# A change to a kernel

A Trainium2 kernel in raw Bass. Each change is traced through the code before it is run; then its result is given, and at the end why.

## The inputs

From the reference program:

~~~python
D_MODEL = 1024
BATCH = 1
SEQ = 512
DEPTH = 1
CONV_CH = D_MODEL
CONV_WIDTH = 31
HEAD_DIM = 64
N_Q_HEADS = 16
N_KV_HEADS = 2
GROUP = N_Q_HEADS // N_KV_HEADS
ATTN_W = N_Q_HEADS * HEAD_DIM
KV_W = N_KV_HEADS * HEAD_DIM
WINDOW = 128
BLOCK = 128
ROPE_THETA = 10000.0
PEER_HEADS = 8
N_KEYS = 128
N_EXPERTS = N_KEYS * N_KEYS
PEER_DKEY = 256
PEER_DHALF = PEER_DKEY // 2
PEER_TOPK = 16
PEER_CHUNK = 128
IN_COLS = 2 * CONV_CH + ATTN_W + 2 * KV_W + 2 * D_MODEL
EPS = 1e-6
NEG = -1e30
PLE_DIM = 256
D_FF = 2816
GLA_HEADS = 4
GLA_DK = 128
GLA_DV = 256
GLA_LOWRANK = 16
GLA_TAU = 16.0
GLA_CHUNK = 64
DSA_HEADS = 8
DSA_LATENT = 128
IDX_HEADS = 8
IDX_DIM = 64
TOPK_MAX = 256
Q_BLOCK = 128
REL_BUCKETS = 32
REL_MAX_DIST = 128
D_IN = sum(IN_SIZES)
_drawn_inputs = setup_inputs
def setup_inputs(seed=0):
    out = dict(first_inputs(seed))
    for name, value in second_inputs(seed + 1).items():
        if name != "x":
            out[name + "_2"] = value
    return out
def setup_inputs(seed=0):
    import zlib
    import numpy as np
    out = dict(_drawn_inputs(seed))
    spreads = {}
    factors = {'norm1_g': 4.358,
     'b_in': 5.183,
     'conv_b': 5.337,
     'conv_ln_g': 4.688,
     'conv_ln_b': 8.0,
     'attn_sinks': 8.0,
     'norm2_g': 5.932,
     'gla_alpha_b_2': 4.569,
     'gla_out_norm_2': 3.973,
     'ckv_norm_2': 6.699,
     'ffn2_norm_2': 3.331,
     'ple_norm_2': 6.674}
    for name, (base, spread) in spreads.items():
        noise = np.random.default_rng([zlib.crc32(name.encode()), seed]).standard_normal(out[name].shape)
        drawn = base * np.exp(spread * noise) if base else spread * noise
        out[name] = __import__('jax').numpy.asarray(drawn.astype(out[name].dtype))
    for name, factor in factors.items():
        out[name] = (out[name] * factor).astype(out[name].dtype)
    return out
~~~

## The kernel

This version passes the check below. Parts that the changes do not touch are left out, as marked.

~~~python
from contextlib import ExitStack
import numpy as np
import concourse.bass as bass
from concourse import mybir
F32 = mybir.dt.float32
BF16 = mybir.dt.bfloat16
F32R = mybir.dt.float32r
I32 = mybir.dt.int32
U32 = mybir.dt.uint32
ALU = mybir.AluOpType
ACT = mybir.ActivationFunctionType
AX = mybir.AxisListType
P = 128
S = 512
D = 1024
KT = D // P
NB = S // P
TAPS = 31
HEADS, HD = 16, 64
PH, NKEY, TOPK = 8, 128, 16
NQ = 8
JQ = NKEY // NQ
FT = 2816 // P
# ... lines 24 to 43 left out
START = {}
SLOTS = 0
for _name, _k in STREAM:
    START[_name] = SLOTS
# ... lines 48 to 55 left out
_n = 0
# ... lines 57 to 62 left out
class Signal:
    def __init__(self, nc, ctx, name):
        self.sem = ctx.enter_context(nc.semaphore(name))
# ... lines 66 to 70 left out
    def plan(self, k):
        base = self.n
        self.n += k
        return base
    def wait(self, e, value):
        e.wait_ge(self.sem, value + self.first)
def build(nc, a, out, stop=99, start=0):
    ctx = ExitStack()
    queues = {"pe": [], "act": [], "dve": [], "pool": [], "sp": []}
    def on(engine):
        def put(f):
            queues[engine].append(f)
            return f
        return put
    def sb(c, name, shape, dt=F32):
        return c.enter_context(nc.sbuf_tensor(name, shape, dt))
    def two_names(c, plain, rounded, shape):
        with ExitStack() as first:
            one = sb(first, plain, shape)
# ... lines 90 to 93 left out
    def sig(name):
        if name not in signals:
            signals[name] = Signal(nc, ctx, "s_" + name)
        return signals[name]
# ... lines 98 to 105 left out
    X = sb(ctx, "x_res", [P, KT, S])
    H, Hh = two_names(ctx, "h_norm", "h_norm_hi", [P, KT, S])
    ring = sb(ctx, "ring", [P, RING, D])
    cst = sb(ctx, "cst", [P, NCOLS])
# ... lines 110 to 115 stand in the diff
    rot = sq[:, SQ["rot"]:SQ["rot"] + P]
    iota = sq[:, SQ["iota"]:SQ["iota"] + P]
    def c_(name, i=0):
        return cst[:, COL[name] + i:COL[name] + i + 1]
    def cd(name, i):
        return col(cst, i + COL[name])
    arrive = [ctx.enter_context(nc.semaphore(f"s_slot{r}")) for r in range(RING)]
    slot_done = sig("slot_done")
    s_const = sig("const").by_dma()
    evac_act = sig("evac_act")
    evac_dve = sig("evac_dve")
    phase = sig("phase")
    on("act")(lambda e: e.sem_inc(evac_act.sem, 4))
    on("dve")(lambda e: e.sem_inc(evac_dve.sem, 4))
    evac_act.n = evac_dve.n = 4
# ... lines 131 to 134 left out
    slot_done.n = 0
    @on("sp")
    def _(e):
        e.dma_start(cst[:, :], a["cols"]).then_inc(s_const.sem, 16)
        e.dma_start(X[:, :, :], a["xT"].rearrange("(k p) s -> p k s", p=P)).then_inc(s_const.sem, 16)
# ... lines 140 to 142 left out
        with e.Fori(1, total // RING) as i:
            for r in range(RING):
                slot_done.wait(e, (i - 1) * RING + r + 1)
                e.dma_start(ring[:, r, :], a["stream"][i * RING + r]).then_inc(arrive[r], 16)
        for n in range(total // RING * RING, total):
            slot_done.wait(e, n - RING + 1)
# ... lines 149 to 151 left out
    def held(e):
        e.sem_inc(s_held.sem, 1)
# ... lines 154 to 164 left out
    def use_slot(e, n0, i, per, r):
        n = n0 + r
        e.wait_ge(arrive[n % RING], i * (16 * per // RING) + 16 * (n // RING + 1))
        return ring[:, n % RING, :]
    def tiles_of(slot):
        return slot.rearrange("p (k c) -> p k c", k=KT)
    s_hi, s_lo = sig("slot_hi"), sig("slot_lo")
    class Split:
# ... lines 173 to 177 left out
        def hi(self, e, i, per, n):
            b = n % self.buffers
            e.wait_ge(arrive[n % RING], i * (16 * per // RING) + 16 * (n // RING + 1))
            slot_done.wait(e, i * per + (n - self.buffers + 1))
            e.activation(self.parts[:, b, 0, :], ring[:, n % RING, :], ACT.Copy)\
                .then_inc(s_hi.sem, 1)
        def lo(self, e, i, per, n):
# ... lines 185 to 187 left out
            e.tensor_tensor(self.parts[:, b, 1, :], ring[:, n % RING, :],
                            self.parts[:, b, 0, :].bitcast(F32), ALU.subtract).then_inc(s_lo.sem, 1)
        def use(self, e, i, per, n):
            s_lo.wait(e, i * per + (n + self.base + 1))
            return [tiles_of(self.parts[:, n % self.buffers, v, :]) for v in range(2)]
        def lows(self, first, count):
            @on("pool")
            def _(e):
                self.loop(e, self.lo, first, count)
# ... lines 197 to 202 left out
            for r in range(count):
                f(e, 0, 4, first + r)
    def product3(e, psum, w, k, x, start, stop):
# ... lines 206 to 222 stand in the diff
            for s, v in others:
                s.wait(e, v)
            for r in range(min(4, n)):
                one(e, 0, r)
            if n >= 8:
                with e.Fori(1, n // 4) as i:
# ... lines 229 to 235 stand in the diff
        def _(e):
# ... lines 237 to 261 stand in the diff
                if k >= 2:
                    s_sqmm.wait(e, b_mm + k - 1)
                elif b_mm:
                    s_sqmm.wait(e, b_mm)
                e.activation(norm_sq[:, k % 2, :], X[:, k, :], ACT.Square).then_inc(s_sq.sem, 1)
            s_sqmm.wait(e, b_mm + KT)
# ... lines 268 to 277 stand in the diff
                s_sq.wait(e, b_sq + k + 1)
                e.matmul(PS[:, bank, :], mean, norm_sq[:, k % 2, :], start=k == 0,
                         stop=k == KT - 1).then_inc(s_sqmm.sem, 1)
        @on("dve")
        def _(e):
# ... lines 283 to 303 stand in the diff
        want = s_h.n if last is None else last
        @on("sp")
        def _(e):
            if last is None:
                s_h.wait(e, want)
                src = H
            else:
                phase.wait(e, want)
                src = X
            e.dma_start(out.rearrange("(k p) s -> p k s", p=P), src[:, :, :]).then_inc(s_out.sem, 16)
            s_out.wait(e, 16)
        go = ctx.enter_context(nc.semaphore("s_go"))
# ... lines 316 to 327 left out
    def glu(name, pairs, tmp, act, func, value, first_wait, split=None, low=None):
        n0 = START[name]
# ... lines 330 to 338 left out
        def _(e):
            for s, v in others:
                s.wait(e, v)
            def one(e, i, r):
                for j in range(2):
# ... lines 344 to 346 left out
                    for k in range(KT):
                        if isinstance(i, int) and r == 0 and j == 0:
                            first_wait[0].wait(e, first_wait[1] + k + 1)
# ... lines 350 to 355 left out
                    m.then_inc(slot_done.sem, 1)
            loop(e, one)
        @on("act")
        def _(e):
            def one(e, i, r):
                if split:
                    split.hi(e, i, 4, n0 + 2 * r + 2)
                slot_done.wait(e, i * 4 + (n0 + 2 * r + 1))
                glu_done.wait(e, i * 2 + (b_done + r - 1))
                act(e, i * 2 + r, tmp[:, r, :], PS[:, 2 * r, :], func).then_inc(glu_gate.sem, 1)
                if split:
                    split.hi(e, i, 4, n0 + 2 * r + 3)
            loop(e, one)
        @on("dve")
        def _(e):
            def one(e, i, r):
                slot_done.wait(e, i * 4 + (n0 + 2 * r + 2))
                glu_gate.wait(e, i * 2 + (b_gate + r + 1))
                value(e, i * 2 + r, PS[:, 2 * r + 1, :], tmp[:, r, :]).then_inc(glu_done.sem, 1)
            loop(e, one)
# ... lines 376 to 380 left out
    def mixer1():
        m = ExitStack()
        U = sb(m, "conv_in", [P, KT, TAPS - 1 + S])
        Y = sb(m, "conv_out", [P, KT, S])
# ... lines 385 to 402 left out
        def _(e):
            e.dma_start(rb[:, :].bitcast(I32), a["positions"].partition_broadcast(P)).then_inc(s_in.sem, 16)
            e.dma_start(M[:, :, :], a["band_mask"]).then_inc(s_in.sem, 16)
            e.dma_start(sinks[:, :], a["sinks"].partition_broadcast(P)).then_inc(s_in.sem, 16)
            e.dma_start(bv[:, :], a["b_v"].partition_broadcast(P)).then_inc(s_in.sem, 16)
            s_const.wait(e, CONST_IN)
        s_zero = sig("m1_zero")
        @on("pool")
        def _(e):
            e.memset(U[:, :, 0:TAPS - 1], 0.0)
            e.memset(kz[:, :, :], 0.0)
# ... lines 414 to 420 stand in the diff
            s_in.wait(e, 64)
            e.tensor_scalar(ra[:, :], rb[:, :].bitcast(I32), c_("inv_freq"), None, ALU.mult)
            for shift, dst in ((0.0, sin), (0.25, cos)):
                e.drain()
                e.tensor_scalar(dst[:, :], ra[:, :], 1.0 / TWO_PI, shift, ALU.mult, ALU.add)
# ... lines 426 to 443 left out
        def _(e):
            for n, dst in enumerate((sin, cos)):
                s_ang.wait(e, n + 1)
                e.activation(dst[:, :], dst[:, :], ACT.Sin).then_inc(s_trig.sem, 1)
# ... lines 448 to 467 left out
        def _(e):
            evac_act.wait(e, e_act)
            for j in range(2):
# ... lines 471 to 473 left out
                mm.then_inc(slot_done.sem, 1)
# ... lines 475 to 479 left out
            mm.then_inc(slot_done.sem, 1)
            for j in range(2):
                evac_act.wait(e, e_act + j + 1)
                e.matmul(PS[:, 4 + j, :], rot, O[:, j, :], start=True, stop=True).then_inc(s_kr.sem, 1)
        @on("act")
        def _(e):
            for j in range(2):
                slot_done.wait(e, n_kv + j + 1)
                e.activation(O[:, j, :], PS[:, j, :], ACT.Identity, bias=c_("b_k", j))\
                    .then_inc(evac_act.sem, 1)
        @on("pool")
        def _(e):
            s_trig.wait(e, 2)
# ... lines 493 to 498 stand in the diff
            e.tensor_tensor(V[:, 1:, :], PS[:, 2, :].rearrange("p (n c) -> p n c", n=NB),
                            view(bv[:, :], [0, NB], [1, P]), ALU.add).then_inc(evac_dve.sem, 1)
            s_trig.wait(e, 2)
            for j in range(2):
# ... lines 503 to 506 left out
                e.drain()
                for half in range(2):
# ... lines 509 to 517 stand in the diff
                e.scalar_tensor_tensor(out=Y[:, c, :], in0=U[:, c, bass.ds(w, S)],
                                       scalar=cd("conv_w", w * KT + c), in1=Y[:, c, :],
                                       op0=ALU.mult, op1=ALU.add)
        n_g = START["gates"]
        g_base = evac_act.plan(16)
# ... lines 523 to 531 left out
        def _(e):
            evac_act.wait(e, q_in + 2)
            evac_dve.wait(e, e_dve + 1)
            s_kz.wait(e, 4)
            def gemm(it, b, j, t):
                w = tiles_of(use_slot(e, n_g, it, 4, 2 * b + j))
                evac_act.wait(e, t * 2 + (g_base + j))
                for k in range(KT):
                    mm = e.matmul(PS[:, 7, :], w[:, k, :], H[:, k, :], start=k == 0, stop=k == KT - 1)
                mm.then_inc(slot_done.sem, 1)
            def one(g, t, it, b):
# ... lines 543 to 555 left out
                for h in range(2):
                    s_ex.wait(e, t * 2 + (h + 1))
                    for c in range(2 * NB):
                        bank = (0 if h else 4) + c // 4
# ... lines 560 to 576 left out
        def _(e):
            s_kz.wait(e, 4)
            def one(g, t, it, b):
                s_qr.wait(e, t)
                e.tensor_tensor(ra[:, :], tile(Q, t), cos[:, :], ALU.mult).then_inc(s_aqc.sem, 1)
            tiles_loop(e, one)
        @on("dve")
        def _(e):
            def one(g, t, it, b):
# ... lines 586 to 590 left out
                e.tensor_tensor(qr[:, b, :], ra[:, :], rb[:, :], ALU.add).then_inc(s_qr.sem, 1)
                for h in range(2):
                    s_sc.wait(e, t * 2 + (h + 1))
                    mx, nm, ds = st[:, h, 0, :], st[:, h, 1, :], st[:, h, 2, :]
                    e.scalar_tensor_tensor(
# ... lines 596 to 598 left out
                        op0=ALU.mult, op1=ALU.add)
                    e.drain()
                    e.tensor_reduce(mx, Sb[:, h, :, :], AX.X, ALU.max)
                    e.drain()
                    e.tensor_scalar(nm, mx, col(sinks, t * 2 + h), -1.0, ALU.max, ALU.mult)
# ... lines 604 to 610 stand in the diff
                    e.reciprocal(st[:, h, 5, :], st[:, h, 5, :])
                    e.drain()
                    s_pv.wait(e, t * 2 + (h + 1))
                    if h == 0:
                        s_ot.wait(e, t)
                    e.tensor_tensor(osb[:, :, h * HD:(h + 1) * HD],
                                    PS[:, 3 if h else 6, 0:NB * HD]
                                    .rearrange("p (n c) -> p n c", n=NB),
# ... lines 619 to 625 stand in the diff
            def gate(t, j):
                slot_done.wait(e, t * 2 + (n_g + j + 1))
                e.activation(tile(G, t * 2 + j), PS[:, 7, :], ACT.Identity, bias=cd("b_gates", t * 2 + j))\
                    .then_inc(evac_act.sem, 1)
            def one(g, t, it, b):
# ... lines 631 to 638 left out
                for h in range(2):
                    s_tr.wait(e, t * 2 + (h + 1))
                    s_pv.wait(e, t * 2)
                    bank = 0 if h else 4
# ... lines 643 to 646 left out
                e.activation(tile(O, t), PS[:, 2, :], ACT.Copy).then_inc(s_oe.sem, 1)
# ... lines 648 to 650 left out
        def _(e):
            e.drain()
            with e.Fori(0, 2 * KT) as i:
                e.activation(tile(G, i), tile(G, i), ACT.Sigmoid).then_inc(s_sg.sem, 1)
# ... lines 655 to 660 left out
        def _(e):
            s_sg.wait(e, 2 * KT)
            with e.Fori(0, KT) as i:
                evac_act.wait(e, i + (ao + 1))
                e.tensor_tensor(tile(H, i), tile(H, i), tile(G, i + KT), ALU.mult).then_inc(s_ao.sem, 1)
# ... lines 666 to 668 left out
        def _(e):
            e.drain().then_inc(s_y.sem, 1)
            s_mu.wait(e, 1)
            for c in range(KT):
                e.tensor_tensor(Y[:, c, :], Y[:, c, :], PS[:, 5, :], ALU.subtract).then_inc(s_xc.sem, 1)
            s_lr.wait(e, 1)
            e.reciprocal(ra[:, :], ra[:, :])
            e.drain()
            for c in range(KT):
                e.scalar_tensor_tensor(out=Y[:, c, :], in0=Y[:, c, :], scalar=c_("ln_g", c),
                                       in1=ra[:, :], op0=ALU.mult, op1=ALU.mult).then_inc(s_ln.sem, 1)
        @on("pe")
        def _(e):
            s_y.wait(e, 1)
            for c in range(KT):
                mm = e.matmul(PS[:, 5, :], mean, Y[:, c, :], start=c == 0, stop=c == KT - 1)
            mm.then_inc(s_mu.sem, 1)
            for c in range(KT):
                s_lsq.wait(e, c + 1)
                e.matmul(PS[:, 6, :], mean, norm_sq[:, c % 2, :], start=c == 0, stop=c == KT - 1)\
                    .then_inc(s_lmm.sem, 1)
        @on("act")
        def _(e):
            for c in range(KT):
                s_xc.wait(e, c + 1)
                if c >= 2:
                    s_lmm.wait(e, c - 1)
                e.activation(norm_sq[:, c % 2, :], Y[:, c, :], ACT.Square).then_inc(s_lsq.sem, 1)
            s_lmm.wait(e, KT)
            e.activation(ra[:, :], PS[:, 6, :], ACT.Sqrt, bias=c_("eps")).then_inc(s_lr.sem, 1)
            for c in range(KT):
                s_ln.wait(e, c + 1)
                e.activation(Y[:, c, :], Y[:, c, :], ACT.Silu, bias=c_("ln_b", c)).then_inc(s_silu.sem, 1)
        pe_gemm("conv_out", KT, lambda k: Y[:, k, :], (s_silu, 0), free=evac_dve)
        merged = evac_dve.n
        def merge(e, t, bank):
            e.tensor_tensor(tile(G, t), bank, tile(G, t), ALU.mult)
            e.drain()
            s_ao.wait(e, t + 1)
# ... lines 708 to 714 stand in the diff
        m = ExitStack()
        low = sb(m, "peer_x_lo", [P, KT, S], F32R)
        A, A_lo = two_names(m, "experts", "experts_lo", [P, 2 * JQ, S])
        TT = sb(m, "picks_T", [P, 2, S])
        gate_row = norm_r
        split = Split(m, "peer_slots", START["peer_q_u0"], START["f1_in"] - START["peer_q_u0"], 2)
# ... lines 721 to 727 left out
        with ExitStack() as only_norm:
            normed = sb(only_norm, "normed", [P, 4, S])
# ... lines 730 to 737 left out
        s_keys = sig("peer_keys").by_dma()
        s_qe, s_psc, s_top, s_u = [sig("peer_" + x) for x in ("q_out", "scores", "top", "u_out")]
        on("act")(lambda e: e.dma_start(keysT[:, :, :], a["keysT"]).then_inc(s_keys.sem, 16))
# ... lines 741 to 747 stand in the diff
                    one(i, i * 2 + b, b)
        on("pe")(lambda e: (s_keys.wait(e, 16), s_h.wait(e, b_h + KT)))
        x = lambda k: (Hh[:, k, :], low[:, k, :])
        @on("pe")
        def _(e):
            def product(bank, w):
                for k in range(KT):
                    mm = product3(e, PS[:, bank, :], w, k, x(k), k == 0, k == KT - 1)
                mm.then_inc(slot_done.sem, 1)
            def one(i, h, b):
# ... lines 758 to 773 left out
        def _(e):
            def one(i, h, b):
                for c in range(2):
                    split.hi(e, i, 8, nq + 4 * b + c + 1)
                    slot_done.wait(e, i * 8 + (nq + 4 * b + c + 1))
                    s_psc.wait(e, h * 2)
                    e.activation(qh[:, c, :], PS[:, c, :], ACT.Copy).then_inc(s_qe.sem, 1)
                for r in range(2):
                    split.hi(e, i, 8, nq + 4 * b + 3 + r)
                    slot_done.wait(e, i * 8 + (nq + 4 * b + 3 + r))
                    e.activation(tile(A, h * 2 + r), PS[:, 4 + r, :], ACT.Gelu).then_inc(s_u.sem, 1)
            heads_loop(e, one)
        @on("dve")
        def _(e):
# ... lines 788 to 801 left out
            def one(i, h, b):
# ... lines 803 to 859 left out
        def _(e):
            s_gx.wait(e, 1)
            v = T[:, 2, :, :]
            e.activation(v, v, ACT.Exp).then_inc(s_ge.sem, 1)
        @on("pe")
        def _(e):
            s_tab.wait(e, 1)
            s_qe.wait(e, 2 * PH)
            for v in range(3):
                for n in range(NB):
                    mm = e.transpose(PS[:, v, n * P:(n + 1) * P], T[:, v, n, :], ident)
                mm.then_inc(s_tt.sem, 1)
        on("act")(lambda e: s_tt.wait(e, 3))
        sc.close()
        gp = sb(m, "gate_parts", [P, 3, S], BF16)
# ... lines 875 to 881 stand in the diff
        GROUPS = S // 16
        on("pe")(lambda e: e.sem_inc(s_wm.sem, 2))
        on("dve")(lambda e: e.sem_inc(s_g.sem, 2))
# ... lines 885 to 891 left out
        def slot_parts(e, n0, o, i, r):
            s_lo.wait(e, o * 64 + i * 4 + (n0 + r + split.base + 1))
            return [split.parts[:, (n0 + r) % 2, v, :] for v in range(2)]
        def u_slot(e, u, n0, i, r):
            w = [tiles_of(p_) for p_ in slot_parts(e, n0, u.o, i, r)]
            s_u.wait(e, u.at(JQ, i * 4 + (r - 1)))
            for k in range(KT):
                mm = product3(e, PS[:, 4 + r % 2, :], w, k, x(k), k == 0, k == KT - 1)
            mm.then_inc(slot_done.sem, 1)
        def v_slot(e, v, n0, s_):
            dh, t = s_ // 8, s_ % 8
            w = slot_parts(e, n0, v.o, 0, s_)
            if dh == 0:
                s_gl.wait(e, v.at(JQ, 2 * t + 2))
            for j in range(2):
                g_ = (G_hi[:, 2 * t + j, :], v.A_lo[:, 2 * t + j, :])
                for d in range(4):
                    if t == 0 and j == 0:
                        s_ve.wait(e, v.at(8, d + 1 if dh else 0))
# ... lines 911 to 915 left out
            mm.then_inc(slot_done.sem, 1)
        def w_group(e, w, g, parity):
# ... lines 918 to 926 stand in the diff
            first_key = w.o * (2 * JQ) + w.q0 * JQ
            e.drain()
            e.tensor_tensor(hot_e[:, :, :],
                            TT[:, 1, bass.ds(s0, 16)].unsqueeze(2).broadcast_to([P, 16, JQ]),
                            iota_b[:, bass.ds(first_key, JQ)].unsqueeze(1).broadcast_to([P, 16, JQ]),
                            ALU.is_equal)
            e.drain()
            s_wm.wait(e, w.at(GROUPS, g + 1))
            held(e)
# ... lines 936 to 952 stand in the diff
        def g_lo(e, v, j):
            s_gh.wait(e, v.at(JQ, j + 1))
            held(e)
            e.tensor_tensor(v.A_lo[:, j, :], v.A[:, j, :], G_hi[:, j, :].bitcast(F32),
                            ALU.subtract).then_inc(s_gl.sem, 1)
        class Window:
# ... lines 959 to 994 left out
            def next_hi(self, e, o, i, r):
# ... lines 996 to 999 left out
                slot_done.wait(e, o * 64 + i * 4 + (n - 1))
                e.activation(split.parts[:, n % 2, 0, :], ring[:, n % RING, :], ACT.Copy)                    .then_inc(s_hi.sem, 1)
            def next_lo(self, e, o, i, r):
# ... lines 1003 to 1005 left out
                s_hi.wait(e, o * 64 + i * 4 + (n + split.base + 1))
                held(e)
                e.tensor_tensor(split.parts[:, n % 2, 1, :], ring[:, n % RING, :],
                                split.parts[:, n % 2, 0, :].bitcast(F32), ALU.subtract)                    .then_inc(s_lo.sem, 1)
# ... lines 1010 to 1018 left out
            def act(self, e, o):
                q = Group(self.q0, o)
                if self.kind == "u":
                    def body(i, r, regular):
                        self.parts(e, o, i, r, regular, self.next_hi, g_hi)
                        slot_done.wait(e, o * 64 + i * 4 + (self.n0 + r + 1))
# ... lines 1025 to 1036 left out
            def dve(self, e, o):
                if self.w0 is not None:
                    s_u.wait(e, Group(self.w0, o).at(JQ, JQ))
# ... lines 1040 to 1045 left out
                else:
                    for s_ in range(16):
                        if self.w0 is not None:
                            self.beside(e, o, one_hots, s_ // 4, s_ % 4, False)
                        if s_ in (8, 15):
                            dh = int(s_ == 15)
                            slot_done.wait(e, o * 64 + (self.n0 + 8 * dh + 8))
                            for d in range(4):
                                e.tensor_tensor(X[:, dh * 4 + d, :], PS[:, d, :],
                                                X[:, dh * 4 + d, :], ALU.add).then_inc(s_ve.sem, 1)
# ... lines 1056 to 1060 left out
        before = [Window("u", 1, 0, 0, 2, early=True, ahead=0)]
# ... lines 1062 to 1065 left out
        after = [Window("v", 6, 7, 0, 2, early=True, ahead=7), Window("v", 7)]
        for name in ("pe", "act", "dve", "pool"):
            def windows(e, name=name):
                def run(w, o):
                    {"pe": w.pe, "act": w.act, "dve": w.dve, "pool": w.pool}[name](e, o)
                for w in before:
                    run(w, 0)
                with e.Fori(0, 3) as o:
                    for w in middle:
                        run(w, o)
                for w in after:
# ... lines 1077 to 1083 stand in the diff
        m = ExitStack()
        F = [sb(m, f"ffn{n}_hidden_{v}", [P, FT, S], F32R) for v in ("hi", "lo")]
# ... lines 1086 to 1095 stand in the diff
            e.drain()
            e.tensor_copy(tile(F[0], p), t)
            e.drain()
            return e.tensor_tensor(tile(F[1], p), t, tile(F[0], p).bitcast(F32), ALU.subtract)
        glu(f"f{n}_in", FT, tmp, lambda e, p, t, bank, f: e.activation(t, bank, f), ACT.Silu,
            hidden, (s_h, b_h), split, low)
        @on("pe")
        def _(e):
            def slot(i, r, first_, last):
                glu_done.wait(e, i * 4 + (first + r + 1))
                w = split.use(e, i, 4, nd + r)
                x = [tile(F[v], i * 4 + r) for v in range(2)]
                for d in range(KT):
# ... lines 1109 to 1114 stand in the diff
            with e.Fori(1, FT // 4) as i:
                for r in range(4):
                    slot(i, r, False, False)
            for r in range(FT % 4):
                slot(FT // 4, r, False, r == FT % 4 - 1)
        on("act")(lambda e: split.loop(e, split.hi, nd + 2, FT - 2))
# ... lines 1121 to 1130 stand in the diff
    def mixer2():
        m = ExitStack()
        qk = sb(m, "gla_qk", [P, 2 * GH, S])
# ... lines 1134 to 1148 left out
        s_in, s_hd = sig("m2_in").by_dma(), sig("m2_evac")
        b_in = s_in.plan(64)
        @on("act")
        def _(e):
# ... lines 1153 to 1159 stand in the diff
        s_al, s_ax, s_dot, s_rel, s_acc = [sig("ix_" + x) for x in
                                           ("alpha", "log", "dots", "relu", "sum")]
        on("dve")(lambda e: e.sem_inc(s_acc.sem, 2))
# ... lines 1163 to 1166 left out
        def _(e):
            s_h.wait(e, b_h + KT)
# ... lines 1169 to 1177 left out
            mm.then_inc(slot_done.sem, 1)
            for j in range(6):
# ... lines 1180 to 1182 left out
                mm.then_inc(slot_done.sem, 1)
# ... lines 1184 to 1202 left out
        def _(e):
            slot_done.wait(e, nh + 1)
            e.activation(gaT, PS[0:16, 0, :], ACT.Copy).then_inc(s_hd.sem, 1)
            e.activation(iw[:, :, :].rearrange("p n h -> p (n h)"), PS[:, 1, 0:32], ACT.Copy,
                         scale=8 ** -0.5).then_inc(s_hd.sem, 1)
            for j, dst in enumerate([ikT] + [iqT[:, t, :] for t in range(4)] + [ckvT[:, :]]):
                slot_done.wait(e, nh + j + 2)
                e.activation(dst, PS[:, 2 + j, :], ACT.Copy).then_inc(s_hd.sem, 1)
# ... lines 1211 to 1224 left out
            e.activation(exf, exf, ACT.Ln, bias=c_("one")).then_inc(s_ax.sem, 1)
# ... lines 1226 to 1235 left out
        def _(e):
# ... lines 1237 to 1239 left out
            e.scalar_tensor_tensor(out=ckvT[:, :], in0=ckvT[:, :], scalar=c_("ckv_n"),
                                   in1=norm_r[:, :], op0=ALU.mult, op1=ALU.mult).then_inc(s_cn.sem, 1)
# ... lines 1242 to 1248 left out
            for x, (n, h) in enumerate(combos):
# ... lines 1250 to 1254 left out
                else:
                    e.scalar_tensor_tensor(out=sc_, in0=r_, scalar=iw[:, n, h:h + 1], in1=sc_,
                                           op0=ALU.mult, op1=ALU.add).then_inc(s_acc.sem, 1)
# ... lines 1258 to 1282 left out
        def _(e):
            with e.Fori(0, 2) as i:
                for r in range(4):
                    slot_done.wait(e, i * 4 + (n_qk + r + 1))
                    e.activation(tile(qk, i * 4 + r), PS[:, r, :], ACT.Copy,
                                 scale=1.0 if r % 2 else P ** -0.5).then_inc(evac_act.sem, 1)
# ... lines 1289 to 1292 left out
        def _(e):
            evac_act.wait(e, v_base)
            s_ce.wait(e, s_ce_n)
            for c in range(2):
                for kp in range(4):
                    w = use_slot(e, nv, 0, 4, 4 * c + kp).rearrange("p (k c) -> p k c", k=2)
                    for k in range(2):
                        for n in range(NB):
                            mm = e.matmul(PS[:, 4 * c + n, :], H[:, 2 * kp + k, n * P:(n + 1) * P],
                                          w[:, k, :], start=kp == 0 and k == 0, stop=kp == 3 and k == 1)
                    mm.then_inc(slot_done.sem, 1)
        @on("act")
        def _(e):
            for c in range(2):
                slot_done.wait(e, nv + 4 * c + 4)
                for n in range(NB):
                    e.activation(v[:, n, c * 512:(c + 1) * 512], PS[:, 4 * c + n, :], ACT.Copy)\
                        .then_inc(evac_act.sem, 1)
# ... lines 1311 to 1384 left out
                    e.tensor_tensor_scan(dd[:, 0, t], view(c_("one"), [0, P]), la[:, bass.ds(h, 1), t]
                                         .rearrange("p a s -> p (a s)"), 0.0, ALU.mult, ALU.add)
# ... lines 1387 to 1523 left out
        def _(e):
# ... lines 1525 to 1540 left out
            with e.Fori(0, 2) as i:
                for r in range(4):
# ... lines 1543 to 1550 left out
                    e.activation(pT[:, :, :].rearrange("p c k -> p (c k)"),
                                 view(PS[:, 4, 0:1], [1, 10 * P]), ACT.Copy).then_inc(d_pt.sem, 1)
                    d_pv.wait(e, h + 1)
                    e.activation(tile(H, h), PS[:, 7, :], ACT.Copy).then_inc(d_o.sem, 1)
# ... lines 1555 to 1575 left out
        def _(e):
# ... lines 1577 to 1582 left out
            with e.Fori(0, 2) as i:
                for r in range(4):
# ... lines 1585 to 1595 left out
                    evac_dve.wait(e, h + y_base)
# ... lines 1597 to 1599 left out
                    mm.then_inc(slot_done.sem, 1)
# ... lines 1601 to 1619 left out
        def _(e):
# ... lines 1621 to 1625 left out
            with e.Fori(0, 2) as i:
                for r in range(4):
# ... lines 1628 to 1649 left out
                    slot_done.wait(e, i * 4 + (ng + r + 1))
                    if r == 0:
                        s_sg.wait(e, 2 * KT)
                    e.tensor_tensor(tile(wide, h), PS[:, 3, :], tile(wide, h), ALU.mult)\
                        .then_inc(evac_dve.sem, 1)
        on("pe")(lambda e: d_o.wait(e, DH))
        pe_gemm("dsa_out", KT, lambda k: H[:, k, :], free=evac_dve)
        merged = evac_dve.n
        def merge(e, t, bank):
            e.tensor_tensor(tile(wide, t + KT), bank, tile(wide, t + KT), ALU.mult)
            e.drain()
# ... lines 1661 to 1667 stand in the diff
    def ple():
        m = ExitStack()
        pT_ = sb(m, "p_T", [P, 2, S])
        pp = sb(m, "p_projected", [P, KT, S])
        gt = sb(m, "ple_gate", [P, KT, S])
# ... lines 1673 to 1679 stand in the diff
            for j in range(2):
                w = use_slot(e, npj, 0, 4, j).rearrange("p (t k c) -> p t k c", t=4, k=2)
                for t in range(4):
                    if j == 1 and t == 3:
                        s_pp.wait(e, 1)
                    for k in range(2):
                        mm = e.matmul(PS[:, (4 * j + t) % 7, :], w[:, t, k, :], pT_[:, k, :],
                                      start=k == 0, stop=k == 1)
                mm.then_inc(slot_done.sem, 1)
        @on("act")
        def _(e):
# ... lines 1691 to 1702 stand in the diff
            e.drain()
            for t in range(KT):
                evac_act.wait(e, g0 + t + 1)
# ... lines 1706 to 1716 stand in the diff
        if n + 1 == stop:
            return finish(phase.n)
    finish()
# ... lines 1720 to 1762 left out
    yield "ple_gate", tiles(i["ple_w_gate_2"][0])
# ... lines 1764 to 1773 left out
def lay_out(i):
# ... lines 1775 to 1788 left out
    one = np.ones((P, 1), np.float32)
# ... lines 1790 to 1831 left out
~~~

## The check

Each version is built for the chip and then run in the instruction-level simulator with its race detector on. The run must end, and the outputs must be finite and agree with the reference within bounds. A version can fail by a data race, a semaphore race, a deadlock, NaN or inf, wrong values, a read of memory that it has not written, or a refusal by the build. The simulator fills memory that was never written with NaN and refuses most reads of bytes that still belong to an earlier tile. The race detector takes semaphore waits and drains, with what follows from them, as order. Queue order serves between TensorE's matmuls and transposes, except in the row-tile case below; on another engine it does not order a compute instruction's write after an earlier compute instruction's read, whatever the distance. It also counts as data races, when nothing orders them, two engines on one PSUM bank and 32-partition quadrant, reads included; two matmuls from different row tiles of one tiling mode into one bank and quadrant; and two Pool instructions in which different Q7 cores both read or both write the same 16 partitions, the cores being counted from each operand's start partition. A wait on an engine's compute instruction covers its earlier compute instructions. Most reads of SBUF or PSUM bytes last written under another tensor's name are refused, padding included.

## Change 1, to the kernel above

~~~diff
--- before.py
+++ after.py
@@ -110,6 +110,7 @@
     sq = sb(ctx, "squares_const", [P, 512])
     norm_sq = sb(ctx, "norm_sq", [P, 2, S])
     norm_r = sb(ctx, "norm_r", [P, S])
+    root_warm = sb(ctx, "root_warm", [P, 1])
     PS = ctx.enter_context(nc.psum_tensor("ps", [P, 8, 512], F32))
     ident = sq[:, SQ["ident"]:SQ["ident"] + P]
     mean = sq[:, SQ["mean"]:SQ["mean"] + P]
@@ -206,17 +207,21 @@
         for v, (a_, b_) in enumerate(THREE):
             mm = e.matmul(psum, w[a_][:, k, :], x[b_], start=start and v == 0, stop=stop and v == 2)
         return mm
-    def pe_gemm(name, n, rhs, first_wait=None, free=evac_act, banks=(0, 1, 2, 3)):
+    def pe_gemm(name, n, rhs, first_wait=None, free=evac_act, banks=(0, 1, 2, 3), split=None):
         n0 = START[name]
         fbase = free.n
         others = [(s, s.n) for s in (evac_act, evac_dve, glu_done)]
         def one(e, i, r):
-            w = tiles_of(use_slot(e, n0, i, 4, r))
+            w = split.use(e, i, 4, n0 + r) if split else tiles_of(use_slot(e, n0, i, 4, r))
             free.wait(e, i * 4 + (fbase + r - 3))
             for k in range(KT):
                 if first_wait and isinstance(i, int) and i == 0 and r == 0:
                     first_wait[0].wait(e, first_wait[1] + k + 1)
-                m = e.matmul(PS[:, banks[r], :], w[:, k, :], rhs(k), start=k == 0, stop=k == KT - 1)
+                if split:
+                    m = product3(e, PS[:, banks[r], :], w, k, rhs(k), k == 0, k == KT - 1)
+                else:
+                    m = e.matmul(PS[:, banks[r], :], w[:, k, :], rhs(k), start=k == 0,
+                                 stop=k == KT - 1)
             m.then_inc(slot_done.sem, 1)
         @on("pe")
         def _(e):
@@ -229,7 +234,8 @@
                     for r in range(4):
                         one(e, i, r)
         return n0
-    def evacuate(engine, name, n, op, done, before=None, banks=(0, 1, 2, 3)):
+    def evacuate(engine, name, n, op, done, before=None, banks=(0, 1, 2, 3), split=None, ahead=2,
+                 slots_after=0):
         n0 = START[name]
         done.plan(n)
         @on(engine)
@@ -237,25 +243,28 @@
             if before:
                 before(e)
             def one(i, r):
+                if split and not (isinstance(i, int) and 4 * i + r + ahead >= n + slots_after):
+                    split.hi(e, i, 4, n0 + r + ahead)
                 slot_done.wait(e, i * 4 + (n0 + r + 1))
                 op(e, i * 4 + r, PS[:, banks[r], :]).then_inc(done.sem, 1)
             if n < 8:
                 for r in range(n):
                     one(0, r)
             else:
-                with e.Fori(0, n // 4) as i:
+                with e.Fori(0, n // 4 - 1) as i:
                     for r in range(4):
                         one(i, r)
+                for r in range(4):
+                    one(n // 4 - 1, r)
     s_sq, s_sqmm, s_root, s_h = sig("norm_sq"), sig("norm_mm"), sig("norm_root"), sig("norm_h")
     s_inv = sig("norm_inv")
     s_nh, s_np = sig("norm_hi"), sig("norm_product")
-    def rms_norm(gain, dst=H, bank=7, ready=None, split=None):
-        b_sq, b_mm, b_root, b_h, b_inv = (s_sq.plan(KT), s_sqmm.plan(KT), s_root.plan(1),
-                                          s_h.plan(KT), s_inv.plan(1))
-        if split:
-            b_np, b_nh = s_np.plan(KT), s_nh.plan(KT)
+    def norm_root(bank=7, ready=None):
+        b_sq, b_mm, b_root, b_inv = s_sq.plan(KT), s_sqmm.plan(KT), s_root.plan(1), s_inv.plan(1)
+        b_h = s_h.n
         @on("act")
         def _(e):
+            e.activation(root_warm[:, :], c_("one"), ACT.Sqrt)
             for k in range(KT):
                 if ready:
                     ready[0].wait(e, ready[1] + k + 1)
@@ -268,10 +277,6 @@
             if b_h:
                 s_h.wait(e, b_h)
             e.activation(norm_r[:, :], PS[:, bank, :], ACT.Sqrt, bias=c_("eps")).then_inc(s_root.sem, 1)
-            if split:
-                for k in range(KT):
-                    s_np.wait(e, b_np + k + 1)
-                    e.activation(Hh[:, k, :], split[1][:, k % 4, :], ACT.Copy).then_inc(s_nh.sem, 1)
         @on("pe")
         def _(e):
             for k in range(KT):
@@ -283,21 +288,32 @@
             s_root.wait(e, b_root + 1)
             e.reciprocal(norm_r[:, :], norm_r[:, :]).then_inc(s_inv.sem, 1)
             s_inv.wait(e, b_inv + 1)
-            if split:
-                low, t = split
-                for k in range(KT + 1):
-                    if k < KT:
-                        e.scalar_tensor_tensor(out=t[:, k % 4, :], in0=X[:, k, :], scalar=c_(gain, k),
-                                               in1=norm_r[:, :], op0=ALU.mult, op1=ALU.mult)\
-                            .then_inc(s_np.sem, 1)
-                    if k:
-                        s_nh.wait(e, b_nh + k)
-                        e.tensor_tensor(low[:, k - 1, :], t[:, (k - 1) % 4, :],
-                                        Hh[:, k - 1, :].bitcast(F32), ALU.subtract).then_inc(s_h.sem, 1)
+    def norm_apply(gain, dst=H, split=None):
+        b_h = s_h.plan(KT)
+        if split:
+            b_np, b_nh = s_np.plan(KT), s_nh.plan(KT)
+            @on("act")
+            def _(e):
+                for k in range(KT):
+                    s_np.wait(e, b_np + k + 1)
+                    e.activation(Hh[:, k, :], split[1][:, k % 4, :], ACT.Copy).then_inc(s_nh.sem, 1)
+        @on("dve")
+        def _(e):
+            def product(t, k):
+                return e.scalar_tensor_tensor(out=t, in0=X[:, k, :], scalar=c_(gain, k),
+                                              in1=norm_r[:, :], op0=ALU.mult, op1=ALU.mult)
+            if not split:
+                for k in range(KT):
+                    product(dst[:, k, :], k).then_inc(s_h.sem, 1)
                 return
-            for k in range(KT):
-                e.scalar_tensor_tensor(out=dst[:, k, :], in0=X[:, k, :], scalar=c_(gain, k),
-                                       in1=norm_r[:, :], op0=ALU.mult, op1=ALU.mult).then_inc(s_h.sem, 1)
+            low, t = split
+            for k in range(KT + 1):
+                if k < KT:
+                    product(t[:, k % 4, :], k).then_inc(s_np.sem, 1)
+                if k:
+                    s_nh.wait(e, b_nh + k)
+                    e.tensor_tensor(low[:, k - 1, :], t[:, (k - 1) % 4, :],
+                                    Hh[:, k - 1, :].bitcast(F32), ALU.subtract).then_inc(s_h.sem, 1)
         return b_h
     def finish(last=None):
         s_out = sig("out").by_dma()
@@ -414,7 +430,8 @@
             e.memset(V[:, 0, :], 0.0).then_inc(s_zero.sem, 1)
         on("pe")(lambda e: s_const.wait(e, CONST_IN))
         on("dve")(lambda e: s_const.wait(e, CONST_IN))
-        b_h = rms_norm("norm1")
+        norm_root()
+        b_h = norm_apply("norm1")
         s_ang, s_trig = sig("m1_angles"), sig("m1_trig")
         @on("dve")
         def _(e):
@@ -493,6 +510,15 @@
             for j in range(2):
                 evac_act.wait(e, e_act + j + 1)
                 e.tensor_tensor(qr[:, j, :], O[:, j, :], cos[:, :], ALU.mult).then_inc(s_kc.sem, 1)
+        EARLY = 9
+        @on("dve")
+        def _(e):
+            e.drain()
+            for c in range(KT):
+                e.tensor_scalar(Y[:, c, :], U[:, c, 0:S], c_("conv_w", c), c_("conv_b", c),
+                                ALU.mult, ALU.add)
+            with e.Fori(1, 1 + EARLY) as w:
+                tap(e, w)
         @on("dve")
         def _(e):
             slot_done.wait(e, n_kv + 3)
@@ -509,9 +535,6 @@
                     h = slice(64 * half, 64 * half + 64)
                     e.tensor_tensor(kz[h, 2 * j + half, P:], qr[h, j, :], rb[h, :], ALU.add)\
                         .then_inc(s_kz.sem, 1)
-            for c in range(KT):
-                e.tensor_scalar(Y[:, c, :], U[:, c, 0:S], c_("conv_w", c), c_("conv_b", c),
-                                ALU.mult, ALU.add)
         def tap(e, w):
             e.drain()
             for c in range(KT):
@@ -604,7 +627,7 @@
                     e.drain()
                     e.tensor_scalar(ds, nm, col(sinks, t * 2 + h), None, ALU.add).then_inc(s_sm.sem, 1)
                 for h in range(2):
-                    tap(e, t * 2 + (h + 1))
+                    tap(e, t * 2 + (h + 1 + EARLY))
                     s_ex.wait(e, t * 2 + (h + 1))
                     e.tensor_tensor(st[:, h, 5, :], st[:, h, 3, :], st[:, h, 4, :], ALU.add)
                     e.drain()
@@ -619,7 +642,7 @@
                                     view(st[:, h, 5, :], [1, NB], [0, HD]), ALU.mult)\
                         .then_inc(s_on.sem, 1)
             tiles_loop(e, one)
-            with e.Fori(2 * KT + 1, TAPS) as w:
+            with e.Fori(2 * KT + 1 + EARLY, TAPS) as w:
                 tap(e, w)
         @on("act")
         def _(e):
@@ -708,7 +731,9 @@
             return e.tensor_tensor(tile(Q, t), tile(G, t), tile(H, t), ALU.add)
         evacuate("dve", "conv_out", KT, merge, evac_dve)
         pe_gemm("w_out", KT, lambda k: Q[:, k, :], (evac_dve, merged), free=evac_dve)
+        added = evac_dve.n
         evac_add("w_out", KT)
+        norm_root(ready=(evac_dve, added))
         barrier()
         m.close()
     def peer():
@@ -741,7 +766,7 @@
         nq = START["peer_q_u0"]
         on("act")(lambda e: split.hi(e, 0, 4, nq))
         split.lows(nq, 33)
-        b_h = rms_norm("norm2", split=(low, normed))
+        b_h = norm_apply("norm2", split=(low, normed))
         def heads_loop(e, one):
             with e.Fori(0, PH // 2) as i:
                 for b in range(2):
@@ -875,7 +900,8 @@
         iota_b = sb(m, "iota_bf16", [P, P], BF16)
         hot_i = sb(m, "key1_one_hot", [P, 2, 16, P], BF16)
         hot_e = sb(m, "key2_one_hot", [P, 16, JQ], BF16)
-        hot_j = sb(m, "gate_at_key2", [P, 2, 3, 16, JQ], BF16)
+        hot_j = sb(m, "gate_at_key2", [P, 2, 16, 3, JQ], BF16)
+        two_w = sb(m, "gate_sum_of_parts", [P, 16, JQ])
         G_hi = sb(m, "gated_hi", [P, JQ, S], F32R)
         s_hot, s_wm, s_g, s_ve, s_gh, s_gl = [sig("w_" + x_) for x_ in (
             "one_hot", "product", "gated", "v_out", "gated_hi", "gated_lo")]
@@ -918,9 +944,12 @@
             s_g.wait(e, w.at(GROUPS, g + 1))
             s_hot.wait(e, w.at(GROUPS, g + 1))
             for u in range(16):
-                for v in range(3):
-                    mm = e.matmul(PS[:, 6 + parity, u * JQ:(u + 1) * JQ], hot_i[:, parity, u, :],
-                                  hot_j[:, parity, v, u, :], start=v == 0, stop=v == 2)
+                c = 2 * u * JQ
+                e.matmul(PS[:, 6 + parity, c:c + 2 * JQ], hot_i[:, parity, u, :],
+                         hot_j[:, parity, u, 0:2, :].rearrange("p v j -> p (v j)"),
+                         start=True, stop=False)
+                mm = e.matmul(PS[:, 6 + parity, c + JQ:c + 2 * JQ], hot_i[:, parity, u, :],
+                              hot_j[:, parity, u, 2, :], start=False, stop=True)
             mm.then_inc(s_wm.sem, 1)
         def one_hots(e, w, g, parity):
             s0 = g * 16
@@ -936,17 +965,20 @@
             e.tensor_tensor(hot_i[:, parity, :, :],
                             TT[:, 0, bass.ds(s0, 16)].unsqueeze(2).broadcast_to([P, 16, P]),
                             view(iota_b[:, :], [0, 16], [1, P]), ALU.is_equal)
-            e.tensor_tensor(hot_j[:, parity, :, :, :],
+            e.tensor_tensor(hot_j[:, parity, :, :, :].rearrange("p s v j -> p v s j"),
                             view(hot_e[:, 0, :], [0, 3], [1, 16 * JQ])
                             .rearrange("p v (s j) -> p v s j", j=JQ),
                             gp[:, :, bass.ds(s0, 16)].unsqueeze(3).broadcast_to([P, 3, 16, JQ]),
                             ALU.mult).then_inc(s_hot.sem, 1)
         def gate(e, w, g, parity):
             s_wm.wait(e, w.at(GROUPS, g + 3))
-            held(e)
+            two = PS[:, 6 + parity, :].rearrange("p (s v j) -> p s v j", v=2, j=JQ)
+            e.tensor_copy(two_w[:, :, :], two[:, :, 0, :])
+            e.drain()
+            e.tensor_tensor(two_w[:, :, :], two_w[:, :, :], two[:, :, 1, :], ALU.add)
+            e.drain()
             At = w.A[:, :, bass.ds(g * 16, 16)]
-            e.tensor_tensor(At, PS[:, 6 + parity, 0:16 * JQ].rearrange("p (s j) -> p j s", j=JQ),
-                            At, ALU.mult).then_inc(s_g.sem, 1)
+            e.tensor_tensor(At, two_w[:, :, :].rearrange("p s j -> p j s"), At, ALU.mult).then_inc(s_g.sem, 1)
         def g_hi(e, v, j):
             s_g.wait(e, v.at(GROUPS, GROUPS + 2))
             e.activation(G_hi[:, j, :], v.A[:, j, :], ACT.Copy).then_inc(s_gh.sem, 1)
@@ -1077,7 +1109,9 @@
                     run(w, 0)
             on(name)(windows)
         s_ve.n = NQ * 8
-        rms_norm("final1", dst=X, ready=(s_ve, s_ve.n - KT))
+        norm_root(ready=(s_ve, s_ve.n - KT))
+        b_h = norm_apply("final1", dst=X)
+        norm_root(ready=(s_h, b_h))
         barrier()
         m.close()
     def ffn(n):
@@ -1086,10 +1120,12 @@
         low = sb(m, f"ffn{n}_x_lo", [P, KT, S], F32R)
         tmp = sb(m, f"ffn{n}_tmp", [P, 4, S])
         n0, nd = START[f"f{n}_in"], START[f"f{n}_out"]
+        s_down = sig("ffn_down")
+        b_down = s_down.plan(KT - 1)
         split = Split(m, f"ffn{n}_slots", n0, 3 * FT)
         split.lows(n0, 3 * FT)
         on("act")(lambda e: [split.hi(e, 0, 4, n0 + r) for r in range(2)])
-        b_h = rms_norm(f"ffn{n}_n", split=(low, tmp))
+        b_h = norm_apply(f"ffn{n}_n", split=(low, tmp))
         first = glu_done.n
         def hidden(e, p, bank, t):
             e.tensor_tensor(t, bank, t, ALU.mult)
@@ -1109,6 +1145,8 @@
                     if first_ and d < 4:
                         glu_done.wait(e, first + FT)
                     mm = product3(e, PS[:, d, :], w, d, x, first_, last)
+                    if last and d < KT - 1:
+                        mm.then_inc(s_down.sem, 1)
                 mm.then_inc(slot_done.sem, 1)
             for r in range(4):
                 slot(0, r, r == 0, False)
@@ -1121,10 +1159,14 @@
         done = evac_dve.plan(KT)
         @on("dve")
         def _(e):
-            slot_done.wait(e, nd + FT)
             for d in range(KT):
+                if d < KT - 1:
+                    s_down.wait(e, b_down + d + 1)
+                else:
+                    slot_done.wait(e, nd + FT)
                 e.scalar_tensor_tensor(out=X[:, d, :], in0=PS[:, d, :], scalar=0.5, in1=X[:, d, :],
                                        op0=ALU.mult, op1=ALU.add).then_inc(evac_dve.sem, 1)
+        norm_root(bank=0, ready=(evac_dve, done))
         barrier()
         m.close()
         return done
@@ -1153,7 +1195,7 @@
             e.dma_start(alw, a["alpha_w"]).then_inc(s_in.sem, 16)
             e.dma_start(lmask[:, :, :], a["level_mask"]).then_inc(s_in.sem, 16)
             e.dma_start(tri[:, :], a["causal"]).then_inc(s_in.sem, 16)
-        b_h = rms_norm("mix_n")
+        b_h = norm_apply("mix_n")
         nh = START["misc"]
         s_root2, s_csq, s_cmm, s_cn, s_ct, s_ce = [sig("ckv_" + x) for x in
                                                    ("root", "square", "mean", "normed", "turned", "tokens")]
@@ -1661,7 +1703,9 @@
             return e.tensor_tensor(tile(wide, t), tile(wide, t + KT), tile(wide, t), ALU.add)
         evacuate("dve", "dsa_out", KT, merge, evac_dve)
         pe_gemm("mix_out", KT, lambda k: wide[:, k, :], (evac_dve, merged), free=evac_dve)
+        added = evac_dve.n
         evac_add("mix_out", KT)
+        norm_root(ready=(evac_dve, added))
         barrier()
         ds_.close()
         m.close()
@@ -1673,7 +1717,11 @@
         s_pin, s_pp, s_pl = sig("ple_in").by_dma(), sig("ple_proj"), sig("ple_out")
         on("act")(lambda e: e.dma_start(pT_[:, :, :], a["pT"].rearrange("(k p) s -> p k s", p=P))
                   .then_inc(s_pin.sem, 16))
-        npj = START["ple_proj"]
+        npj, npg = START["ple_proj"], START["ple_gate"]
+        low = sb(m, "ple_x_lo", [P, KT, S], F32R)
+        normed = sb(m, "ple_normed", [P, 4, S])
+        split = Split(m, "ple_slots", npg, KT)
+        split.lows(npg, KT)
         @on("pe")
         def _(e):
             s_pin.wait(e, 16)
@@ -1691,12 +1739,14 @@
             for t in range(KT):
                 slot_done.wait(e, npj + t // 4 + 1)
                 e.activation(pp[:, t, :], PS[:, t % 7, :], ACT.Copy).then_inc(s_pp.sem, 1)
-        b_h = rms_norm("ple_n")
+        split_first = 2
+        on("act")(lambda e: [split.hi(e, 0, 4, npg + r) for r in range(split_first)])
+        b_h = norm_apply("ple_n", split=(low, normed))
         on("pe")(lambda e: s_pp.wait(e, KT))
-        pe_gemm("ple_gate", KT, lambda k: H[:, k, :], (s_h, b_h))
+        pe_gemm("ple_gate", KT, lambda k: (Hh[:, k, :], low[:, k, :]), (s_h, b_h), split=split)
         g0 = evac_act.n
         evacuate("act", "ple_gate", KT, lambda e, t, bank: e.activation(tile(gt, t), bank, ACT.Sigmoid),
-                 evac_act)
+                 evac_act, split=split)
         s_pl.plan(KT)
         @on("dve")
         def _(e):
@@ -1706,11 +1756,13 @@
                 e.tensor_tensor(gt[:, t, :], gt[:, t, :], pp[:, t, :], ALU.mult)
                 e.drain()
                 e.tensor_tensor(X[:, t, :], X[:, t, :], gt[:, t, :], ALU.add).then_inc(s_pl.sem, 1)
-        rms_norm("final2", ready=(s_pl, 0))
+        norm_root(ready=(s_pl, 0))
+        norm_apply("final2")
         m.close()
     phases = [mixer1, peer, lambda: ffn(1), mixer2, lambda: ffn(2), ple]
     if start:
         skip_constants()
+        norm_root()
     for n, f in enumerate(phases):
         if n >= start:
             f()
~~~

### Trace

1. Hunks in order.
- `root_warm` [P,1] is added.
- `pe_gemm` and `evacuate` gain `split`; `evacuate` peels its last four tiles.
- `rms_norm` becomes `norm_root` (norm_sq, bank 7 or another, norm_r) and `norm_apply` (s_h, Hh, low).
- mixer1: Y init and taps 1..9 move ahead of the V/kz block, and tap indices shift by EARLY.
- mixer1, peer, ffn and mixer2 run the next root before their barrier.
- peer: `hot_j` is re-laid, `two_w` is added, the PSUM bank layout goes to 32 columns per u, and `gate` is rebuilt without `held`.
- ffn: `s_down` releases banks 0 to 6 one by one.
- ple: the gate product becomes a split product.

2. `root_warm`. `e.activation(root_warm[:, :], c_("one"), ACT.Sqrt)` reads `cst`, and nothing reads the result. ScalarE must have `cols` by then. Its next instruction already read X, which rides the same `s_const`, and `s_const.wait(e, CONST_IN)` stands in a mixer1 function whose engine line is left out. Two warm writes are ordered: Square's `s_sq` goes to PE, and `s_sqmm.wait(e, b_mm + KT)` returns before the next one.

3. `norm_root` counts. `b_h = s_h.n` is taken without planning. At mixer1's first call it is 0, so no wait. At peer's end the first root sees every earlier apply. `norm_apply("final1", dst=X)` then plans 8 and the second root waits for `s_h` = b_h+8 before writing `norm_r`. Could Sqrt overwrite `norm_r` under the products? No: that wait covers all eight. Could bank 7 be rewritten while the first Sqrt reads it? PE's k=0 matmul waits for `s_sq` of a Square queued after that Sqrt, and a wait on an engine's compute instruction covers its earlier compute instructions. X written by DVE after Square reads: DVE waits for `s_root`, which follows all Squares. In the second root Square k waits `s_h` b_h+k+1.

4. mixer1 and mixer2 tails. `added = evac_dve.n` is taken before `evac_add` plans its 8, so Square k waits for added+k+1, the right X tile. Bank 7 was last read by ScalarE in mixer1, before its Squares. norm_sq was last read by PE for the LayerNorm mean in mixer1; `evac_dve` depends on PE's later `slot_done`, which covers those matmuls.

5. ffn tail. FT = 22; the last slot is `slot(5, 1, False, True)`. Its d = 0..6 each give `s_down`, giving b_down+1..+7, and d = 7 gives only `slot_done`. DVE reads bank d after b_down+d+1, and bank 7 after nd+22. PE is writing other banks meanwhile, so there is no bank collision. The second ffn starts from b_down = 7. `norm_root(bank=0, ready=(evac_dve, done))`: PE's first matmul into bank 0 waits for a Square that waits done+1, which is the DVE read of bank 0 finished. DVE may then read banks 1..7 while PE writes bank 0: different banks. The following phase writes bank 0 only after a barrier, whose body is left out; in mixer2 its misc matmuls also wait `s_h`.

6. `evacuate` with n = 8: `Fori(0, 1)`, then i = 1 as an integer for r = 0..3. `slot_done` targets run n0+1..n0+4, then n0+5..n0+8, with tiles 0..7. Each is covered once.

7. Taps. Early: 1..9. The loop gives t*2+h+10, which is 10..25. Tail: `Fori(26, 31)` gives 26..30. With the init as tap 0, all 31 run once. `tap` is defined after the block, but the queued function runs later. U tiles come from DVE's own glu writes, closed by `e.drain()`. The zero pad `U[:, :, 0:30]` is Pool's memset. Is it ordered with the moved read? Formerly the read followed the kz loop, which is ordered by Pool's `s_kc` or by an `s_zero` wait. Which DVE line waits for `s_zero` is left out, so this stays an open risk; the printed lines show no race by themselves. Y has no earlier user, and each tap drains before reading Y.

8. `w_group`. JQ = 16, c = 32u, so u = 15 ends at column 512: exactly one bank. The first matmul has start=True over 32 columns: v=0 in the left half, v=1 in the right. The Trainium skill's PSUM page says such a matmul clears the bits of the whole bank but no data, so earlier u keep their sums, which are complete. The second adds v=2 to columns c+16..c+31, whose bits were just set. Left + right = v0+v1+v2. `hot_j[:, parity, u, 0:2, :]` is 32 contiguous bf16, and it is written through "p v s j", matching the [P,3,16,16] operands.

9. `gate`. `two` is [P,16,2,16] in one bank. Copy, drain, add with one PSUM input, drain, then multiply. A VectorE op may take one PSUM tensor, and the add has one. `s_g` comes after both PSUM reads, so PE's reuse of the bank two groups later is safe. The view "p s j -> p j s" gives [P,16,16], matching At. The removed `held` only incremented a semaphore in the printed body.

10. `two_w` is single. Could the next gate's copy write it while the previous multiply still reads it? Queue order does not order that, and where no `one_hots` stands between the two gates `s_wm` of group g covers only gate g-2. `one_hots` contains two `e.drain()` calls, and a group's `one_hots` between consecutive gates closes it. The call order of `gate` is in lines left out; a tail with two adjacent gates would be unordered. Nothing printed shows such a pair, so it is a risk and not a finding.

11. Peer space, with RING taken as 4: common X 16384, H 16384, ring 16384, sq 2048, norm_sq 4096, norm_r 2048, root_warm about 32 = 57376. Peer: low 16384, A 65536, TT 4096, slots 16384, gp 3072, iota 256, hot_i 8192, hot_e 512, hot_j 3072, two_w 1024, G_hi 32768 = 151296. Sum 208672 of about 212,800 leaves about 4,100 for `cst` and unseen tensors. The columns named (248 taps and some 20 vectors of 8) are under 2 KiB, so it fits as far as printed.

12. ple. Up front hi handles npg, npg+1. In the loop trip r = 0..3 gives npg+2..npg+5; the integer trip i = 1 gives slots 6 and 7, and 4+r+2 >= 8 skips r = 2, 3. Eight hi meet `lows(npg, KT)`. Hi of slot 2 waits for at most slot 0 done, and PE needs the first two, `s_pp` and `s_h` for that, so there is no cycle. ScalarE does its norm copies before the evacuations, as PE requires. `t[k % 4]`: rewriting at k follows the wait for nh k-1, whose chain passes product k-2, issued after the subtract of k-4. Hh is read as Hh; then `norm_apply("final2")` rewrites H after `s_pl`, which follows every PE read, and `finish` reads H. About 24 KiB plus slots is added in a phase with few tensors, so space is not tight.

13. Weighing: no certain fault appears. Open are the order of U's pad (step 7) and adjacent gates on `two_w` (step 10), both of which would be data races. The riskiest new access is the copy into `two_w`, closed by the drains in `one_hots` where one stands between gates. The forecast is a pass, with a data race as the likeliest alternative.

Verdict before the run: it passes the check (chance of passing: 69 in 100).

### Result

The version deadlocked.

~~~text
DeadlockException: Deadlock detected!
simulate(): machine quiescent with 6 timeline(s) still parked — deadlock:
  Core 0: PE waits for DVE, DVE waits for PE.
  The program has branches, so an instruction said to be still to come may never run.
  Core 0: PE is stuck at I-1023 (RegisterMove, just after kernel.py:284): s_norm_h (Sem117) is 17 and must be >= 25. DVE I-15101 (TensorScalarPtr, kernel.py:303) would add 1, but comes 1462 instructions after I-12993, where DVE is stuck; 47 more instructions would add to it.
  Core 0: DVE is stuck at I-12993 (TensorCopy, kernel.py:830): s_peer_scores (Sem153) is 1 and must be >= 3. PE I-1106 (Matmult, kernel.py:791) would add 1, but comes 60 instructions after I-1023, where PE is stuck; 3 more instructions would add to it.
  Core 0: PL is stuck at I-16130 (EventSemaphore, just before kernel.py:189): s_slot_hi (Sem112) is 3 and must be >= 4. ACT I-10127 (Activation, kernel.py:183) adds 1 on each pass of its loop, and ACT is stuck in that loop at I-17175; 130 more instructions would add to it.
  Core 0: ACT is stuck at I-17175 (FusedRegOps, just before kernel.py:805): s_slot_done (Sem104) is 68 and must be >= 69. PE I-1062 (Matmult, kernel.py:208) would add 1, but comes 27 instructions after I-1023, where PE is stuck; 192 more instructions would add to it.
  Core 0: SP is stuck at I-17087 (FusedRegOps, just before kernel.py:147): s_slot_done (Sem104) is 68 and must be >= 69. PE I-1062 (Matmult, kernel.py:208) would add 1, but comes 27 instructions after I-1023, where PE is stuck; 192 more instructions would add to it.
~~~

## Trying a fix

PE waits for s_norm_h >= 25 and holds 17; DVE waits for s_peer_scores, which PE raises later. Signal.wait adds self.first. Two applies, norm1 and norm2, raise s_norm_h by 16, so 17 implies an offset of 1. Peer's first PE wait should want 8 + KT + 1 = 17, already reached. But it is a queued lambda that reads b_h when it is emitted. The change's `b_h = norm_apply("final1", dst=X)` rebinds that same peer local to 16, so the lambda asks for 16 + 8 + 1 = 25. Final1's products stand behind DVE's stuck instruction, which closes the cycle. The repair can leave norm2's base bound to b_h. A separate name for final1's base also protects any left-out closure over b_h. The other printed phases bind b_h only once, and norm_root's b_h is its own local.

~~~diff
--- before.py
+++ after.py
@@ -1111,6 +1111,6 @@
         s_ve.n = NQ * 8
         norm_root(ready=(s_ve, s_ve.n - KT))
-        b_h = norm_apply("final1", dst=X)
-        norm_root(ready=(s_h, b_h))
+        b_final = norm_apply("final1", dst=X)
+        norm_root(ready=(s_h, b_final))
         barrier()
         m.close()
~~~

The PE wait returns to 17, which the message shows as reached, while the second root still receives base 16 because its tuple is built at once. No count, instruction or byte of memory is added. What remains is whatever the deadlock hid: adjacent gates on two_w, the new bank layout, the ffn release counts and the split product in ple. Those counts agree on the printed lines, so a pass is likelier than a data race. Chance of passing: 80 in 100.

The patched version failed with a data race.

~~~text
RaceCondition: Single-core race (core 0)
WRITE(gate_sum_of_parts) without proper synchronization with prior op READ(gate_sum_of_parts) which is DVE instruction #1073, but this WRITE is only synchronized with DVE instructions through #1072.
Prior Instruction I-13306 : DVE TensorTensor out=[dt.float32@experts_set:R[DVE_tmp_13307][[16384, 128], [512, 16], [1, 16]]] in=[dt.float32@gate_sum_of_parts_set:[[256, 128], [1, 16], [16, 16]], dt.float32@experts_set:R[DVE_tmp_13307][[16384, 128], [512, 16], [1, 16]]] op=AluOpType.mult  update:S[s_w_gated]++1
Current Instruction I-13312 : DVE TensorCopy wait:S[s_w_product]>=R[DVE_tmp_13309] out=[dt.float32@gate_sum_of_parts_set:[[256, 128], [1, 256]]] in=[dt.float32@ps_set+3584:[[4096, 128], [32, 16], [1, 16]]] 
~~~

### A second try, on top of the first

The first repair was right: its deadlock is gone, and the run now reaches peer's gates, where a race it hid shows. This is the open risk of step 10. Prior I-13306, DVE #1073, is gate's final multiply, which reads two_w; current I-13312 is the next gate's TensorCopy, which writes it. Only DVE work through #1072 is ordered, the end of the drain before the multiply. The copy's s_w_product wait asks for an older group's product, which does not depend on that multiply, and no one_hots lies between these two calls, likely in a left-out tail. The change made two_w a single buffer without ordering its reuse. Every gate needs its predecessor's multiply finished before its copy. A drain inside gate covers all call sites; placed before the s_wm wait, it leaves that wait on the copy. The hot_e rewrite already has its drain.

~~~diff
--- before.py
+++ after.py
@@ -972,4 +972,5 @@
                             ALU.mult).then_inc(s_hot.sem, 1)
         def gate(e, w, g, parity):
+            e.drain()
             s_wm.wait(e, w.at(GROUPS, g + 3))
             two = PS[:, 6 + parity, :].rearrange("p (s v j) -> p s v j", v=2, j=JQ)
~~~

The drain completes the previous multiply before the next copy may start, wherever gate is called. It waits only for earlier DVE instructions, so it adds no cycle between engines, and it changes no semaphore count or memory. The wait for PE's product still precedes the PSUM read. Unseen faults may remain in the later windows, the ffn bank releases or the split gate of ple, though their printed counts and reuse chains agree; a pass is the likelier end. Chance of passing: 84 in 100.

The patched version passed the check.

The run confirms both patches together: the check passes, though the patched version was not run on a chip. The drain closes the race but stands before every gate, so it repeats order where `one_hots` already drains. Nothing else of the change is given up. "asks for an older group's product" is false: g + 3, with the initial 2, asks for the gate's own group. That product waits for the gate two groups back and for its own group's `one_hots`; with no `one_hots` between the two gates, it still does not cover the previous gate's multiply. "likely in a left-out tail" is a guess.

## Why change 1 failed

`on` only does `queues[engine].append(f)`, so a queued lambda runs after its phase function has returned, and Python's closure rule gives it the last value of a name. Before the change, `rms_norm("final1", ...)` discarded its result, so the lambda kept norm2's base. A chip would hang as well: the built program holds the unsatisfiable wait, and the Trainium skill's page on hangs lists such waits as a cause.

The second fault is a write after a read on one engine. Under the check, DVE's queue order does not order it; a drain or a wait must. The old `gate` had no intermediate buffer.

The trace in hindsight. Step 3 is where the trace missed the first fault. It followed "`norm_apply("final1", dst=X)` then plans 8" and checked the second root's wait, but never asked who else in `peer()` reads the name that the new line assigns. The printed lambda and the body of `on` were enough. Step 7 even relies on a queued function running later.

Step 13's "no certain fault appears" falls with it, since the hang comes on every schedule.

Step 10 named the second fault correctly, down to the two adjacent gates sharing `two_w`, but left it as a risk because the calls are left out. The first run stopped before reaching it; the next one showed it as a data race. The patched version drains at the head of `gate`, where the printed code needs no knowledge of the call order.

To carry over. When a change assigns a name inside a function that queues closures to run later, search that function for closures already reading the name, and recompute their waits with its last value. When it adds a scratch buffer that is used again, check that each rewrite is ordered after the last read of the old contents, for every order in which the function is called. A drain or a wait at the call sites can give that order; one inside the function gives it without knowledge of the calls.
